# A change to a kernel

A Trainium2 kernel in raw Bass. Each change is traced through the code before it is run; then its result is given, and at the end why.

## The inputs

From the reference program:

~~~python
D_MODEL = 1024
BATCH = 1
SEQ = 512
DEPTH = 2
CHUNK = 64
EPS = 1e-6
N_EVEN = (DEPTH + 1) // 2
N_ODD = DEPTH // 2
A_WIDTH = 512
A_BLOCKS = 8
A_BLOCK = A_WIDTH // A_BLOCKS
CONV_WIDTH = 4
RG_C = 8.0
B_HEADS = 8
B_HEAD_DIM = 64
B_WIDTH = B_HEADS * B_HEAD_DIM
LEFT_CHUNKS = 8
BAND = LEFT_CHUNKS + 1
REL_CLIP = 256
AB_IN = 2 * A_WIDTH + 3 * B_WIDTH
AB_MIX = A_WIDTH + B_WIDTH
C_HEADS = 8
C_DK = 128
C_DV = 128
C_WIDTH = C_HEADS * C_DK
C_IN = 2 * C_HEADS * C_DK + 2 * C_HEADS * C_DV
N_GROUPS = 4
EXPERTS_PER_GROUP = 8
N_EXPERTS = N_GROUPS * EXPERTS_PER_GROUP
TOP_K = 2
D_EXPERT = 512
MOE_BLOCK = 128
kernel_name = "hybrid_rglru_chunkattn_hgrn2_hmoe"
_drawn_inputs = setup_inputs
def setup_inputs(seed: int = 0) -> dict:
    key = jax.random.key(seed)
    ks = jax.random.split(key, 24)
    def nrm(k, shape, scale):
        return jax.random.normal(k, shape, jnp.float32) * scale
    u = jax.random.uniform(ks[11], (N_EVEN, A_WIDTH), jnp.float32, minval=0.9, maxval=0.999)
    log_a = jnp.log(u) / RG_C
    rg_lambda = log_a - jnp.log(-jnp.expm1(log_a))
    return {
        "x": nrm(ks[0], (BATCH, SEQ, D_MODEL), 1.0),
        "norm_mix_g": 1.0 + nrm(ks[1], (DEPTH, D_MODEL), 0.02),
        "norm_ffn_g": 1.0 + nrm(ks[2], (DEPTH, D_MODEL), 0.02),
        "norm_final_g": 1.0 + nrm(ks[3], (D_MODEL,), 0.02),
        "ab_w_in": nrm(ks[4], (N_EVEN, D_MODEL, AB_IN), D_MODEL ** -0.5),
        "ab_conv_w": nrm(ks[5], (N_EVEN, CONV_WIDTH, A_WIDTH), CONV_WIDTH ** -0.5),
        "ab_conv_b": nrm(ks[6], (N_EVEN, A_WIDTH), 0.01),
        "rg_w_a": nrm(ks[7], (N_EVEN, A_BLOCKS, A_BLOCK, A_BLOCK), A_BLOCK ** -0.5),
        "rg_b_a": nrm(ks[8], (N_EVEN, A_WIDTH), 0.01),
        "rg_w_x": nrm(ks[9], (N_EVEN, A_BLOCKS, A_BLOCK, A_BLOCK), A_BLOCK ** -0.5),
        "rg_b_x": nrm(ks[10], (N_EVEN, A_WIDTH), 0.01),
        "rg_lambda": rg_lambda,
        "attn_rel_bias": nrm(ks[12], (N_EVEN, B_HEADS, 2 * REL_CLIP + 1), 0.1),
        "ab_w_out": nrm(ks[13], (N_EVEN, AB_MIX, D_MODEL), AB_MIX ** -0.5),
        "c_w_in": nrm(ks[14], (N_ODD, D_MODEL, C_IN), D_MODEL ** -0.5),
        "c_lb_logits": nrm(ks[15], (N_ODD + 1, C_WIDTH), 0.5),
        "c_norm_g": 1.0 + nrm(ks[16], (N_ODD, C_HEADS * C_DV), 0.02),
        "c_w_out": nrm(ks[17], (N_ODD, C_HEADS * C_DV, D_MODEL), (C_HEADS * C_DV) ** -0.5),
        "moe_router_group": nrm(ks[18], (DEPTH, D_MODEL, N_GROUPS), D_MODEL ** -0.5),
        "moe_router_expert": nrm(ks[19], (DEPTH, D_MODEL, N_EXPERTS), D_MODEL ** -0.5),
        "moe_w_gate": nrm(ks[20], (DEPTH, N_EXPERTS, D_MODEL, D_EXPERT), D_MODEL ** -0.5),
        "moe_w_up": nrm(ks[21], (DEPTH, N_EXPERTS, D_MODEL, D_EXPERT), D_MODEL ** -0.5),
        "moe_w_down": nrm(ks[22], (DEPTH, N_EXPERTS, D_EXPERT, D_MODEL), D_EXPERT ** -0.5),
    }
def setup_inputs(seed=0):
    import zlib
    import numpy as np
    out = dict(_drawn_inputs(seed))
    spreads = {}
    factors = {'norm_final_g': 8.991, 'rg_b_a': 22.563, 'rg_b_x': 5.039, 'c_norm_g': 3.296}
    for name, (base, spread) in spreads.items():
        noise = np.random.default_rng([zlib.crc32(name.encode()), seed]).standard_normal(out[name].shape)
        drawn = base * np.exp(spread * noise) if base else spread * noise
        out[name] = __import__('jax').numpy.asarray(drawn.astype(out[name].dtype))
    for name, factor in factors.items():
        out[name] = (out[name] * factor).astype(out[name].dtype)
    return out
~~~

## The kernel

This version passes the check below. Parts that the changes do not touch are left out, as marked.

~~~python
from contextlib import ExitStack
import numpy as np
import concourse.bass as bass
from concourse import mybir
ALU = mybir.AluOpType
ACT = mybir.ActivationFunctionType
AX = mybir.AxisListType
F32 = mybir.dt.float32
U32 = mybir.dt.uint32
I32 = mybir.dt.int32
P = 128
D = 1024
T = 512
NT = T // P
NC = D // P
# ... lines 16 to 21 left out
LEVELS = 7
NG, NPG = 4, 8
NE = NG * NPG
F = 512
FC = F // P
CAP = 64
# ... lines 28 to 39 left out
class Steps:
    def __init__(self, eng, sem):
        self.eng, self.sem, self.base, self.n = eng, sem, 0, 0
    def then(self, ins):
        self.n += 1
        ins.then_inc(self.sem, 1)
        self.eng.wait_ge(self.sem, self.base + self.n)
def trunk(nc, x, cols, final_g, ab_w_in, rg_w_a, rg_w_x, bias_rev, ab_w_out, c_w_in, c_w_out, router,
          w_gate, w_up, w_down, out, phases=4):
    with ExitStack() as ctx:
        def sb(name, shape, dt=F32):
            return ctx.enter_context(nc.sbuf_tensor("sb_" + name, shape, dt))
        def sem(name):
            return ctx.enter_context(nc.semaphore(name))
        h = sb("h", [P, NT, D])
        xh = sb("xh", [P, NT, D])
        xT = sb("xT", [P, NC, T])
        ident = sb("ident", [P, P])
        tri = sb("tri", [P, P])
        ones = sb("ones", [P, P])
        iota = sb("iota", [P, CAP])
# ... lines 61 to 74 left out
        xi = sb("xi", [CAP, NE], U32)
        ri = sb("ri", [CAP, NE], U32)
        gi = [sb(f"gi{j}", [CAP, 1], U32) for j in range(2)]
# ... lines 78 to 89 left out
        xg_d = [nc.dram_tensor(f"norm_rows{l}", [T, D], F32).ap() for l in range(2)]
        bias_d = nc.dram_tensor("bias_rows", [HEADS_B, 640], F32).ap()
        ps = [ctx.enter_context(nc.psum_tensor(f"ps{b}", [P, 512], F32)) for b in range(8)]
        at, o = {}, 0
# ... lines 94 to 98 left out
        def carve(base, sizes):
# ... lines 100 to 109 left out
            assert pos <= base.shape[1], (pos, base.shape)
# ... lines 111 to 116 left out
        m0.update(carve(flat(xh), [("xa", (4, T + 4))]))
# ... lines 118 to 121 left out
                            ("rs", (T,))])
        m1.update(carve(flat(xh), [("y", (8, T))]))
        me = carve(scr[:], [("rows", (4, D)), ("xgT", (2, NC * CAP)), ("hT", (FC * CAP,)), ("silu", (2, F)),
                            ("hrow", (F,)), ("lg", (NT, NG + NE)), ("em", (NT, NE)), ("key", (NT, NE)),
# ... lines 126 to 132 stand in the diff
        ring_in = {(r, s): sem(f"ring_in_{r}{s}") for r in "ab" for s in range(3)}
        x_in = [sem(f"x_in{t}") for t in range(NT)]
        vec_in, diag_in, router_in, final_in = (sem(n) for n in ("vec_in", "diag_in", "router_in", "final_in"))
        rtab_in, rtab_full, rtab_out, strip_ready = (sem(n) for n in ("rtab_in", "rtab_full", "rtab_out",
                                                                      "strip_ready"))
        strip_in = [sem(f"strip_in{j}") for j in range(2)]
        made, dve_made, diag_zero, eps_made = (sem(n) for n in ("made", "dve_made", "diag_zero", "eps_made"))
        dve_step, pool_step = sem("dve_step"), sem("pool_step")
        lam_exp, cl_ready, lb_in, lb_exp, lb_ready = (sem(n) for n in ("lam_exp", "cl_ready", "lb_in", "lb_exp",
                                                                       "lb_ready"))
        lam_in = sem("lam_in")
        ss_ready, std_ready, rstd_ready, xh_ready, h_ready = (sem(n) for n in ("ss_ready", "std_ready", "rstd_ready",
                                                                               "xh_ready", "h_ready"))
        out_ready, out_stored = sem("out_ready"), sem("out_stored")
        xc_ready, rg_x, rg_a, rg_t, rg_m2, rg_m, gelu_in, gelu_t, ya_ready = (
            sem(n) for n in ("xc_ready", "rg_x", "rg_a", "rg_t", "rg_m2", "rg_m", "gelu_in", "gelu_t", "ya_ready"))
        score_max, prob_exp, prob_ready = sem("score_max"), sem("prob_exp"), sem("prob_ready")
        (f_ready, kk_ready, lf_ready, b_ready, sgg_ready, e_sub, e_exp, qk_ready, eb_ready, dl_sub, dl_exp, qe_ready,
         kh_ready, osq_ready, rs_ready, y_ready) = (
# ... lines 152 to 159 stand in the diff
        moving = sem("moving")
# ... lines 161 to 167 stand in the diff
        ov = [{k: sem(f"more{l}_{k}") for k in ("w", "pe", "dve", "act", "idx", "gather", "scatter", "tab", "tabpe",
# ... lines 169 to 175 stand in the diff
                for half in range(2):
                    bk.add(("xt", n, t, half), (2 * t + half) % (6 if n % 2 else 8))
        def plan_out(l):
            for nb in range(2):
                for t in range(NT):
                    bk.add(("out", l, t, nb), (nb * 4 + t + (6, 0)[l]) % 8)
        def plan_moe(l):
            bk.add(("lgT", l), 6)
            bk.add(("lg", l), 7)
# ... lines 185 to 191 stand in the diff
            for m in range(4):
                bk.add((name, m), first + m)
        for m in range(4):
# ... lines 195 to 228 left out
        def wait_full(eng, job):
            b, n = bk.jobs[job]
            eng.wait_ge(filled[b], n + 1)
        def wait_drained(eng, job):
            b, n = bk.jobs[job]
            eng.wait_ge(drained[b], n + 1)
        def drains(ins, job):
            ins.then_inc(drained[bk.jobs[job][0]], 1)
        def bank(job):
            return ps[bk.jobs[job][0]]
# ... lines 239 to 261 left out
        def _(sp):
# ... lines 263 to 265 left out
            def w0_load(i):
# ... lines 267 to 269 left out
                sp.dma_start(wblock(r, s, NC), src.rearrange("(c p) n -> p c n", p=P)).then_inc(ring_in[(r, s)], 16)
# ... lines 271 to 297 left out
            def expert_load(l, e, j, first):
                r = exp_ring(j)
                srcs = [w[l, bass.ds(e, 1)].rearrange("a (c p) n -> p (a c) n", p=P) for w in (w_gate, w_up, w_down)]
                for s, b in enumerate((BG, BG, BY)):
                    if not first:
                        sp.wait_ge(filled[b], e + (moe_base[l][b] - 1))
                    sp.dma_start(wblock(r, s, (NC, NC, FC)[s]), srcs[s]).then_inc(ring_in[(r, s)], 16)
# ... lines 305 to 346 left out
            for t in range(NT):
                sp.wait_ge(out_ready, t + 1)
                sp.dma_start(out[0, t * P:(t + 1) * P, :], xh[:, t, :]).then_inc(out_stored, 16)
            sp.wait_ge(out_stored, 16 * NT)
        @block.tensor
        def _(pe):
            def opens(job):
                b, n = bk.jobs[job]
                if n > 0:
                    pe.wait_ge(drained[b], n)
                return ps[b]
            def fills(ins, job):
                ins.then_inc(filled[bk.jobs[job][0]], 1)
            def turn_rows(n, tiles=range(NT)):
                for t in tiles:
                    pe.wait_ge(xh_ready, n * NT + t + 1)
                    for half in range(2):
                        job = ("xt", n, t, half)
                        dst = opens(job)
                        for c in range(4):
                            mm = nc.tensor.transpose(dst[:, c * P:(c + 1) * P],
# ... lines 368 to 373 left out
            def out_part(l, block, y, t, nb, c):
# ... lines 375 to 379 left out
                mm = nc.tensor.matmul(bank(job)[:], y[:, c, t * P:(t + 1) * P], wblock(r, s, NC)[:, c, :],
# ... lines 381 to 388 left out
            def proj0(i, name):
# ... lines 390 to 392 left out
                for m in range(4):
                    job = (name, m)
                    dst = opens(job)
                    for c in range(NC):
# ... lines 397 to 400 left out
                        mm = nc.tensor.matmul(dst[:], a, b, start=(c == 0), stop=(c == NC - 1))
# ... lines 402 to 412 left out
            def turn_probs(n):
# ... lines 414 to 416 left out
                for kt in range(i + 1):
                    mm = nc.tensor.transpose(dst[:, kt * P:(kt + 1) * P], m0["s"][:, n % 3, kt * P:(kt + 1) * P],
                                             ident[:])
                fills(mm, ("T", n))
            def values(n):
# ... lines 422 to 428 left out
                for kt in range(i + 1):
                    mm = nc.tensor.matmul(dst[lo:lo + 64, 0:P], m0["v"][:, kt, hd * 64:(hd + 1) * 64],
# ... lines 431 to 463 left out
                    out_part(0, w0_in[5], m0["y"], t, 0, c)
                if n >= 2:
                    values(n - 2)
# ... lines 467 to 481 stand in the diff
                    for s in range(2):
                        mm = nc.tensor.matmul(ps[BG][64 * s:64 * s + CAP, :], me["xgT"][:, j, c * CAP:(c + 1) * CAP],
                                              wblock(r, s, NC)[:, c, :], start=(c == 0), stop=(c == NC - 1))
                return mm
            def turn_hidden():
                for c in range(FC):
                    mm = nc.tensor.transpose(ps[BH][:, c * CAP:(c + 1) * CAP], me["hrow"][0:CAP, c * P:(c + 1) * P],
                                             ident[0:CAP, 0:CAP])
                return mm
            def down(r):
                for c in range(FC):
                    for z in range(2):
                        mm = nc.tensor.matmul(ps[BY][64 * z:64 * z + CAP, :], me["hT"][:, c * CAP:(c + 1) * CAP],
# ... lines 495 to 513 stand in the diff
                down(r).then_inc(filled[BY], 1)
            def more_blocks(l):
                pe.wait_ge(flag_ready, l + 1)
                more = pe.value_load(flag[0:1, l:l + 1], min_val=0, max_val=1)
                o, per_e = ov[l], BLOCKS - 1
                with pe.If(more > 0):
                    pe.wait_ge(drained[BY], moe_base[l][BY] + NE)
                    pe.sem_inc(o["pe"], 1)
                    with pe.Fori(0, per_e) as b:
                        pe.wait_ge(o["tab"], b * 2 + 1)
                        for i in range(2 * NT):
                            mm = nc.tensor.matmul(ps[6][0:CAP, 0:NE], me["A"][:, i // NT, i % NT, :],
                                                  me["B"][:, i // NT, i % NT, :], start=(i == 0), stop=(i == 2 * NT - 1))
                        mm.then_inc(o["tabpe"], 1)
                    with pe.Fori(0, NE) as e:
                        with pe.Fori(0, per_e) as b:
                            n = e * per_e + b
# ... lines 531 to 537 stand in the diff
                            pe.sem_inc(turning, 1)
                            turn_hidden().then_inc(o["pe"], 1)
                            pe.wait_ge(o["dve"], n * 4 + 3)
                            down("a").then_inc(o["pe"], 1)
            def moe(l):
# ... lines 543 to 545 left out
                dst = opens(("lgT", l))
                for t in range(NT):
# ... lines 548 to 550 left out
                    for c in range(NC):
                        mm = nc.tensor.matmul(dst[0:NG + NE, t * P:(t + 1) * P], rt[:, l, c, :],
                                              xT[:, c, t * P:(t + 1) * P], start=(c == 0), stop=(c == NC - 1))
                fills(mm, ("lgT", l))
                wait_drained(pe, ("lgT", l))
                dst = opens(("lg", l))
                for t in range(NT):
                    mm = nc.tensor.transpose(dst[:, t * 64:t * 64 + NG + NE], me["lgT"][0:NG + NE, t * P:(t + 1) * P],
                                             ident[0:NG + NE, 0:NG + NE])
                fills(mm, ("lg", l))
                pe.wait_ge(one_hot, l + 1)
                dst = opens(("pos", l))
                nc.tensor.matmul(dst[:, 0:NT * NE], tri[:], me["M"].rearrange("p t n -> p (t n)"),
                                 start=True, stop=False)
                nc.tensor.matmul(dst[:, NE:NT * NE], ones[:], me["Msum"][:, 0:NT - 1, :].rearrange("p t n -> p (t n)"),
                                 start=False, stop=True)
                mm = nc.tensor.matmul(dst[:, 256:256 + NE], ones[:], me["Msum"][:, NT - 1, :], start=True, stop=True)
                fills(mm, ("pos", l))
                pe.wait_ge(slots_hot, l + 1)
                dst = opens(("tab", l))
                for i in range(2 * NT):
# ... lines 572 to 583 stand in the diff
                r, s, n = w1_in[H]
                if k == 0:
                    pe.wait_ge(ring_in[(r, s)], 16 * n)
                w = rings[r][:, s, :].rearrange("p (c k n) -> p c k n", c=NC, k=4)
                dst = opens(("c", H, k))
                if k == 2:
                    for t in range(NT):
                        for c in range(NC):
                            mm = nc.tensor.matmul(dst[:, t * P:(t + 1) * P], xT[:, c, t * P:(t + 1) * P], w[:, c, k, :],
                                                  start=(c == 0), stop=(c == NC - 1))
                else:
                    for c in range(NC):
                        mm = nc.tensor.matmul(dst[:], w[:, c, k, :], xT[:, c, :], start=(c == 0), stop=(c == NC - 1))
                fills(mm, ("c", H, k))
            def level(H, L):
# ... lines 599 to 606 left out
                for j in range(NT):
                    sl = slice(j * P, (j + 1) * P)
                    mm = nc.tensor.matmul(dst[:, sl], a[:, sl], b[:, sl], start=True, stop=True)
                fills(mm, ("lev", H, L))
            def turn_keys(H):
                pe.wait_ge(kh_ready, H + 1)
                dst = opens(("khT", H))
                for j in range(NT - 1):
                    mm = nc.tensor.transpose(dst[:, j * P:(j + 1) * P], m1["dl"][:, j, :], ident[:])
                fills(mm, ("khT", H))
            def chunk_states(H):
# ... lines 618 to 620 left out
                for j in range(NT - 1):
                    sl = slice(j * P, (j + 1) * P)
                    mm = nc.tensor.matmul(dst[:, sl], m1["kh"][:, j, :], m1["v"][:, H % 2, sl], start=True, stop=True)
                fills(mm, ("dst", H))
            def head_out(H):
# ... lines 626 to 629 left out
                for j in range(NT):
                    sl = slice(j * P, (j + 1) * P)
                    mm = nc.tensor.matmul(dst[:, sl], m1["v"][:, H % 2, sl], m1["attn"][:, H % 2, sl],
                                          start=True, stop=(j == 0))
                    if j > 0:
                        mm = nc.tensor.matmul(dst[:, sl], m1["st"][:, H % 2, (j - 1) * P:j * P], m1["qe"][:, H % 2, sl],
# ... lines 636 to 666 left out
        def _(act):
            A = nc.scalar.activation
            def norm(n):
                squares = [xh[:, t, :] for t in range(NT)] if n != 3 else [me["fin_g"]] * NT
                if n > 0:
                    A(warm[:], eps_t[:], ACT.Sqrt).then_inc(act_step, 1)
                for t in range(NT):
# ... lines 674 to 681 left out
                        act.wait_ge(eps_made, 1)
                    if n == 3 and t > 0:
                        act.wait_ge(ss_ready, n * NT + t)
                    A(squares[t], h[:, t, :], ACT.Square, accum_out=ss[:, n, t:t + 1]).then_inc(ss_ready, 1)
# ... lines 686 to 696 stand in the diff
            act.wait_ge(lb_in, 2)
            A(lbt[:, 2:4, :], lbt[:, 0:2, :], ACT.Exp).then_inc(lb_exp, 1)
            for m in range(4):
                wait_full(act, ("xa", m))
                drains(A(m0["xa"][:, m, 3:3 + T], bank(("xa", m))[:], ACT.Copy), ("xa", m))
            for m in range(4):
                wait_full(act, ("ga", m))
                drains(A(m0["ga"][:, m, :], bank(("ga", m))[:], ACT.Copy), ("ga", m))
            for m in range(4):
                for name, dst, b in (("ra", "r", "b_a"), ("ix", "i", "b_x")):
                    wait_full(act, (name, m))
                    drains(A(m0[dst][:, m, :], bank((name, m))[:], ACT.Sigmoid, bias=at[b][:, m:m + 1]), (name, m))
            act.wait_ge(cl_ready, 2)
            for m in range(4):
                wait_drained(act, ("ra", m))
                A(m0["a"][:, m, :], m0["r"][:, m, :], ACT.Exp, scale=cl[:, 0, m:m + 1]).then_inc(rg_a, 1)
            act.wait_ge(rg_a, 4)
            for m in range(4):
                A(m0["r"][:, m, :], m0["r"][:, m, :], ACT.Tanh, scale=cl[:, 1, m:m + 1]).then_inc(rg_t, 1)
            act.wait_ge(gelu_in, 1)
            A(m0["xa"][:, :, 0:T], m0["xa"][:, :, 0:T], ACT.Tanh, scale=GELU_B).then_inc(gelu_t, 1)
            for m in range(4):
                wait_full(act, ("k", m))
                drains(A(m0["k"][:, m, :], bank(("k", m))[:], ACT.Copy), ("k", m))
            act.wait_ge(rg_m2, 1)
            A(m0["xc"], m0["xc"], ACT.Sqrt).then_inc(rg_m, 1)
            for m in range(4):
                wait_full(act, ("v", m))
                drains(A(m0["v"][:, m, :], bank(("v", m))[:], ACT.Copy), ("v", m))
            for n in range(NA + 1):
                if n < NA:
                    N = (n % NT + 1) * P
                    act.wait_ge(score_max, n + 1)
                    A(m0["s"][:, n % 3, 0:N], m0["s"][:, n % 3, 0:N], ACT.Exp, bias=m0["nmx"][:, n:n + 1],
                      accum_out=m0["sum"][:, n:n + 1]).then_inc(prob_exp, 1)
                if n >= 1:
                    q = n - 1
                    N = (q % NT + 1) * P
                    wait_full(act, ("T", q))
# ... lines 736 to 747 stand in the diff
                A(me["rows"][0:CAP, 2 + j, 0:512], ps[BY][0:CAP, :], ACT.Copy).then_inc(half_out, 1)
            def more_blocks(l):
                act.wait_ge(flag_ready, l + 1)
# ... lines 751 to 756 stand in the diff
                        act.wait_ge(o["pe"], n * 4 + 5)
                        A(me["rows"][0:CAP, 2, 0:512], ps[BY][0:CAP, :], ACT.Copy).then_inc(o["act"], 1)
            def moe(l):
                norm(2 * l + 1)
# ... lines 761 to 771 stand in the diff
                for j in range(2):
                    act.wait_ge(scattered[j], 16 * (SCATTER_BASE + NE // 2))
                act.wait_ge(ov_done, l + 1)
# ... lines 775 to 780 left out
            def exp_level(G, L):
                act.wait_ge(e_sub, G * LEVELS + L)
                A(m1["e"][:, L % 2, :], m1["e"][:, L % 2, :], ACT.Exp).then_inc(e_exp, 1)
            for H in range(HEADS_C + 2):
                new, G, O = H < HEADS_C, H - 1, H - 2
                core, outp = 0 <= G < HEADS_C, O >= 0
                if core:
# ... lines 788 to 793 left out
                    A(m1["eb"], m1["b"][:, G % 2, :], ACT.Exp).then_inc(eb_ready, 1)
                    act.wait_ge(dl_sub, G + 1)
                    A(m1["dl"], m1["dl"], ACT.Exp).then_inc(dl_exp, 1)
                if new:
# ... lines 798 to 801 left out
                    drains(A(m1["f"], bank(("c", H, 0))[:], ACT.Sigmoid), ("c", H, 0))
                if outp:
# ... lines 804 to 806 left out
                    A(m1["sq"], bank(("o", O))[:], ACT.Square).then_inc(osq_ready, 1)
# ... lines 808 to 810 left out
                if new:
# ... lines 812 to 814 left out
                    A(m1["b"][:, H % 2, :], m1["f"], ACT.Ln).then_inc(lf_ready, 1)
                if outp:
# ... lines 817 to 819 left out
                    drains(A(m1["rs"], bank(("osum", O))[:], ACT.Ln, bias=eps_t[:, 0:1], scale=1.0 / P), ("osum", O))
                    wait_drained(act, ("osum", O))
                    A(m1["rs"], m1["rs"], ACT.Exp, scale=-0.5).then_inc(rs_ready, 1)
                if core:
# ... lines 824 to 826 left out
                    drains(A(m1["kh"].rearrange("p a b -> p (a b)"), bank(("khT", G))[:, 0:3 * P], ACT.Copy), ("khT", G))
                    exp_level(G, 5)
                    exp_level(G, 6)
                if new:
                    wait_full(act, ("c", H, 2))
                    drains(A(m1["v"][:, H % 2, :], bank(("c", H, 2))[:], ACT.Copy), ("c", H, 2))
                if core:
                    exp_level(G, 7)
                if new:
# ... lines 836 to 840 left out
                    drains(A(m1["q"][:, H % 2, :], bank(("c", H, 1))[:], ACT.Silu), ("c", H, 1))
                    wait_full(act, ("c", H, 3))
                    drains(A(m1["sg"][:, H % 2, :], bank(("c", H, 3))[:], ACT.Silu), ("c", H, 3))
# ... lines 844 to 846 left out
        def _(pool):
# ... lines 848 to 860 left out
            g.iota(gkey[:], [[-1, NG]], base=NG, channel_multiplier=0, allow_small_or_imprecise_dtypes=True
                   ).then_inc(made, 1)
            g.iota(ekey[:], [[-1, NE]], base=NE, channel_multiplier=0, allow_small_or_imprecise_dtypes=True
                   ).then_inc(made, 1)
            g.iota(tokval[:], [[T, 2], [P, NT]], base=1, channel_multiplier=1,
# ... lines 866 to 868 left out
            for L in range(1, LEVELS + 1):
# ... lines 870 to 875 left out
                st.then(g.affine_select(out=w, in_=w, compare_op=ALU.is_ge, fill=0.0, base=0,
                                        pattern=[[-2 * m, nb], [0, m]], channel_multiplier=1))
                ins = g.affine_select(out=w, in_=w, compare_op=ALU.is_gt, fill=0.0, base=m,
                                      pattern=[[2 * m, nb], [0, m]], channel_multiplier=-1)
                if L < LEVELS:
# ... lines 881 to 891 stand in the diff
                                     in_=me["rows"][0:CAP, 2 + j, :], in_offset=None,
# ... lines 893 to 923 stand in the diff
                step(1, 0, 1)
                with pool.Fori(1, NE // 2 - 1) as i:
                    step(i * 2, i, 0)
                    step(i * 2 + 1, i, 1)
                step(NE - 2, NE // 2 - 1, 0, ahead=False)
                step(NE - 1, NE // 2 - 1, 1, ahead=False)
# ... lines 930 to 932 left out
                pool.sem_inc(ov_done, 1)
            def more_blocks(l):
                pool.wait_ge(flag_ready, l + 1)
                more = pool.value_load(flag[0:1, l:l + 1], min_val=0, max_val=1)
                o, per_e = ov[l], BLOCKS - 1
# ... lines 938 to 943 stand in the diff
                            col = b * NE + e
                            g.tensor_copy(gi[0][:], xio[:, bass.ds(col, 1)]).then_inc(o["idx"], 1)
                            g.tensor_copy(si[0][:], rio[:, bass.ds(col, 1)]).then_inc(o["idx"], 1)
                            pool.wait_ge(o["idx"], n * 2 + 2)
                            pool.sem_inc(moving, 1)
                            g.indirect_dma_start(out=me["rows"][0:CAP, 0, :], out_offset=None, in_=xg_d[l],
                                                 in_offset=bass.IndirectOffsetOnAxis(ap=gi[0][:, 0:1], axis=0),
                                                 bounds_check=T - 1, oob_is_err=False).then_inc(o["gather"], 16)
                            pool.wait_ge(o["dve"], n * 4 + 4)
                            pool.sem_inc(moving, 1)
                            g.indirect_dma_start(out=y_d[l],
                                                 out_offset=bass.IndirectOffsetOnAxis(ap=si[0][:, 0:1], axis=0),
                                                 in_=me["rows"][0:CAP, 2, :], in_offset=None,
                                                 bounds_check=2 * T - 1, oob_is_err=False).then_inc(o["scatter"], 16)
                            pool.wait_ge(o["scatter"], n * 16 + 16)
                            pool.sem_inc(moving, 1)
# ... lines 960 to 1008 left out
        def _(dve):
# ... lines 1010 to 1014 left out
            def norm_rows(n, t):
# ... lines 1016 to 1018 left out
                v.tensor_scalar(xh[:, t, :], h[:, t, :], rstd[:, n, t:t + 1], None, ALU.mult).then_inc(xh_ready, 1)
# ... lines 1020 to 1028 left out
            def add_out(l, nb, t):
# ... lines 1030 to 1032 left out
                drains(v.tensor_tensor(hh, bank(job)[:], hh, ALU.add), job)
# ... lines 1034 to 1127 left out
            for n in range(NA + 3):
                if n < NA:
# ... lines 1130 to 1137 left out
                    drains(v.tensor_tensor_reduce(m0["s"][:, n % 3, 0:N], bank(("S", n))[:, 0:N],
# ... lines 1139 to 1160 left out
            def route(l):
                lg, em, key, M0, M1, M = (me[k] for k in ("lg", "em", "key", "M0", "M1", "M"))
# ... lines 1163 to 1169 left out
                wait_full(dve, ("lgT", l))
                drains(v.tensor_copy(me["lgT"][0:NG + NE, :], bank(("lgT", l))[0:NG + NE, :]), ("lgT", l))
                wait_full(dve, job)
                drains(v.tensor_copy(lg, bank(job)[:, 0:256].rearrange("p (t n) -> p t n", t=NT)[:, :, 0:NG + NE]), job)
# ... lines 1174 to 1201 left out
                st.then(v.tensor_tensor(M, M0, M1, ALU.add))
                Ms = me["Msum"]
                v.tensor_copy(Ms[:, 0, :], M[:, 0, :])
                v.tensor_tensor(Ms[:, 2, :], M[:, 1, :], M[:, 2, :], ALU.add)
                st.then(v.tensor_tensor(Ms[:, 1, :], M[:, 0, :], M[:, 1, :], ALU.add))
                v.tensor_tensor(Ms[:, 3, :], Ms[:, 2, :], M[:, 3, :], ALU.add)
                st.then(v.tensor_tensor(Ms[:, 2, :], Ms[:, 2, :], M[:, 0, :], ALU.add))
                v.tensor_tensor(Ms[:, 3, :], Ms[:, 3, :], M[:, 0, :], ALU.add).then_inc(one_hot, 1)
                st.then(v.tensor_tensor(ex[:, :, 0:NG], lg[:, :, 0:NG], one(wt(0), NG), ALU.subtract))
                v.tensor_tensor(ex[:, :, NG], wt(3), wt(2), ALU.subtract).then_inc(route_in, 1)
                job = ("pos", l)
                for k, Mk in ((0, M0), (1, M1)):
                    if k == 0:
                        wait_full(dve, job)
                    st.then(v.tensor_tensor(em, bank(job)[:, 0:NT * NE].rearrange("p (t n) -> p t n", t=NT), Mk, ALU.mult))
                    st.then(v.tensor_reduce(pos[:, k, :], em, AX.X, ALU.add))
                for k, Mk in ((0, M0), (1, M1)):
                    st.then(v.tensor_tensor(me["B"][:, k, :, :], Mk, one(tokval[:, k, :], NE), ALU.mult))
                    ins = v.tensor_tensor(me["A"][:, k, :, :], row(iota, CAP), one(pos[:, k, :], CAP), ALU.is_equal)
                    if k == 0:
# ... lines 1222 to 1227 stand in the diff
                job = ("tab", l)
                wait_full(dve, job)
                tab = me["tab"][0:CAP, :, :]
                drains(v.tensor_copy(tab[:, 0, :], bank(job)[0:CAP, 0:NE]), job)
                wait_drained(dve, job)
                st.then(v.tensor_scalar(tab[:, 1, :], tab[:, 0, :], 0.0, OFF, ALU.is_equal, ALU.mult))
# ... lines 1234 to 1236 left out
                v.tensor_copy(ri[:], tab[:, 1, :]).then_inc(table_ready, 1)
                v.tensor_tensor(xi[:], tab[:, 1, :], tab[:, 2, :], ALU.add).then_inc(table_ready, 1)
                dve.wait_ge(route_exp, l + 1)
# ... lines 1240 to 1242 left out
                st.then(v.reciprocal(gates[:, 0, :], wt(6)))
                st.then(v.tensor_tensor(gates[:, 1, :], gates[:, 0, :], ex[:, :, NG], ALU.mult))
            def times_gain(l, dst):
# ... lines 1246 to 1267 stand in the diff
                v.tensor_copy(me["hT"], ps[BH][:, 0:FC * CAP]).then_inc(drained[BH], 1)
                dve.wait_ge(half_out, e + (l * NE + 1))
                if not (isinstance(k, int) and k == 0):
                    dve.wait_ge(scattered[j], k * 16 + 16 * l * (NE // 2))
                v.tensor_copy(me["rows"][0:CAP, 2 + j, 512:1024], ps[BY][64:128, :]).then_inc(drained[BY], 1)
            def more_blocks(l):
                dve.wait_ge(flag_ready, l + 1)
# ... lines 1275 to 1277 left out
                with dve.If(more > 0):
                    dve.wait_ge(o["pe"], 1)
                    tab = me["tab"][0:CAP, :, :]
                    with dve.Fori(0, per_e) as b:
                        so = Steps(dve, s2)
                        so.base = b * 5
                        so.then(v.tensor_scalar(iota[:], iota[:], float(CAP), None, ALU.add))
                        for k in range(2):
                            ins = v.tensor_tensor(me["A"][:, k, :, :], iota[:].unsqueeze(1).broadcast_to([P, NT, CAP]),
                                                  me["pos"][:, k, :].unsqueeze(2).broadcast_to([P, NT, CAP]),
                                                  ALU.is_equal)
# ... lines 1289 to 1299 left out
                    v.tensor_scalar(iota[:], iota[:], -float(CAP * per_e), None, ALU.add).then_inc(s2, 1)
                    dve.wait_ge(s2, per_e * 5 + 1)
                    with dve.Fori(0, NE * per_e) as n:
                        dve.wait_ge(o["pe"], n * 4 + 2)
                        times_gain(l, me["xgT"][:, 0, :]).then_inc(o["dve"], 1)
# ... lines 1305 to 1307 left out
                        v.tensor_copy(me["hT"], ps[BH][:, 0:FC * CAP]).then_inc(o["dve"], 1)
                        dve.wait_ge(o["act"], n * 2 + 2)
                        v.tensor_copy(me["rows"][0:CAP, 2, 512:1024], ps[BY][64:128, :]).then_inc(o["dve"], 1)
# ... lines 1311 to 1316 left out
            def final(t):
                norm_col(4, t)
                dve.wait_ge(rstd_ready, 4 * NT + t + 1)
                dve.wait_ge(final_in, 16)
                v.scalar_tensor_tensor(out=xh[:, t, :], in0=h[:, t, :], scalar=rstd[:, 4, t:t + 1], in1=me["fin_g"],
# ... lines 1322 to 1335 stand in the diff
                        combine(l, t)
                    if 1 <= t <= NT:
                        if l == 0:
# ... lines 1339 to 1350 left out
            def sub_level(G, L):
# ... lines 1352 to 1358 left out
                last = G * LEVELS + L - 2 if L > 2 else G * LEVELS + (0 if L == 1 else -1)
                if last > 0:
                    dve.wait_ge(qk_ready, last)
                v.tensor_tensor(e[:, :, 0:m], mid, b[:, :, 0:m], ALU.subtract)
                v.tensor_tensor(e[:, :, m:2 * m], b[:, :, m:2 * m], mid, ALU.subtract).then_inc(e_sub, 1)
            def take_level(G, L):
# ... lines 1365 to 1368 left out
                if L == 0:
                    if G >= 2:
                        wait_full(dve, ("o", G - 2))
                    drains(v.tensor_tensor(dst, src, ident[:].unsqueeze(1).broadcast_to([P, NT, P]), ALU.mult), job)
                else:
                    wait_drained(dve, ("lev", G, L - 1))
                    drains(v.copy_predicated(dst, masks[:, L - 1, :].bitcast(U32).unsqueeze(1).broadcast_to([P, NT, P]), src), job)
            for H in range(HEADS_C + 2):
# ... lines 1377 to 1400 left out
                if outp:
                    dve.wait_ge(rs_ready, O + 1)
                    wait_full(dve, ("o", O))
                    drains(v.tensor_tensor(m1["rs"], bank(("o", O))[:], m1["rs"], ALU.mult), ("o", O))
# ... lines 1405 to 1465 left out
~~~

## The check

Each version is built for the chip and then run in the instruction-level simulator with its race detector on. The run must end, and the outputs must be finite and agree with the reference within bounds. A version can fail by a data race, a semaphore race, a deadlock, NaN or inf, wrong values, a read of memory that it has not written, or a refusal by the build. The simulator fills memory that was never written with NaN and refuses most reads of bytes that still belong to an earlier tile.

## Change 1, to the kernel above

~~~diff
--- before.py
+++ after.py
@@ -126,7 +126,8 @@
                             ("M0", (NT, NE)), ("M1", (NT, NE)), ("M", (NT, NE)), ("pos", (2, NT)),
                             ("A", (2, NT, CAP)), ("B", (2, NT, NE)), ("g4", (NT, NG)), ("goh", (NT, NG)),
                             ("ex", (NT, 5)), ("tab", (3, NE)), ("w", (12, NT)), ("fin_g", (D,)),
-                            ("lgT", (T,)), ("Msum", (NT, NE))])
+                            ("lgT", (T,)), ("Msum", (NT, NE)),
+                            ("sel", (2, NT * CAP)), ("picked", (512,)), ("slots", (NT, NE)), ("slot", (2, NT))])
         yrows = flat(ring_b)[:, 0:2 * NT * D].rearrange("p (a d) -> p a d", d=D)
         filled = [sem(f"filled{b}") for b in range(8)]
         drained = [sem(f"drained{b}") for b in range(8)]
@@ -152,8 +153,8 @@
             sem(n) for n in ("f_ready", "kk_ready", "lf_ready", "b_ready", "sgg_ready", "e_sub", "e_exp", "qk_ready",
                              "eb_ready", "dl_sub", "dl_exp", "qe_ready", "kh_ready", "osq_ready", "rs_ready",
                              "y_ready"))
-        (xh_stored, route_in, route_exp, one_hot, slots_hot, table_ready, flag_ready) = (
-            sem(n) for n in ("xh_stored", "route_in", "route_exp", "one_hot", "slots_hot", "table_ready",
+        (route_in, route_exp, one_hot, slots_hot, table_ready, flag_ready) = (
+            sem(n) for n in ("route_in", "route_exp", "one_hot", "slots_hot", "table_ready",
                              "flag_ready"))
         pool_rows = sem("pool_rows")
         ov_done = sem("more_done")
@@ -161,7 +162,8 @@
         turning = sem("turning")
         silu_ready, half_out = sem("silu_ready"), sem("half_out")
         idx_copied = sem("idx_copied")
-        gathered = [sem(f"gathered{j}") for j in range(2)]
+        xh_stored = [sem(f"xh_stored{l}") for l in range(2)]
+        col_ready, sel_ready = sem("col_ready"), sem("sel_ready")
         scattered = [sem(f"scattered{j}") for j in range(2)]
         yrow_in = [sem(f"yrow_in{t}") for t in range(NT)]
         rsum_ready, act_step = sem("rsum_ready"), sem("act_step")
@@ -169,7 +171,7 @@
                                                 "step")} for l in range(2)]
         bk = Banks(8)
         moe_base = []
-        BX, BG, BH, BY = 0, 1, 2, 3
+        BX, BG, BH, BY, BR = 0, 1, 2, 3, 4
         NA = HEADS_B * NT
         def plan_norm(n):
             for t in range(NT):
@@ -185,7 +187,7 @@
             bk.add(("pos", l), 7)
             bk.add(("tab", l), 6)
             moe_base.append(list(bk.uses))
-            for b in (BX, BG, BH, BY):
+            for b in (BX, BG, BH, BY, BR):
                 bk.uses[b] += NE
         plan_norm(0)
         for name, first in (("xa", 0), ("ga", 4), ("q", 0)):
@@ -467,15 +469,26 @@
             for n in (NA - 2, NA - 1):
                 wait_drained(pe, ("O", n))
             out_proj(0, w0_in[5:7], m0["y"], [7, 7, 0, 0])
-            def rows_in(l, e, k, j):
-                pe.wait_ge(gathered[j], k * 16 + 16 * (l * (NE // 2) + 1))
+            def pick_rows(l, e, j):
+                pe.wait_ge(sel_ready, e + (l * NE + 1))
+                pe.wait_ge(drained[BR], e + moe_base[l][BR])
+                pe.sem_inc(turning, 1)
+                for t in range(NT):
+                    for z in range(2):
+                        mm = nc.tensor.matmul(ps[BR][64 * z:64 * z + CAP, :], me["sel"][:, j, t * CAP:(t + 1) * CAP],
+                                              xh[:, t, z * 512:(z + 1) * 512], start=(t == 0), stop=(t == NT - 1))
+                mm.then_inc(filled[BR], 1)
+            def turn_picked(l, e):
+                pe.wait_ge(drained[BR], e + (moe_base[l][BR] + 1))
                 pe.wait_ge(drained[BX], e + moe_base[l][BX])
                 pe.sem_inc(turning, 1)
-                turn_in(j).then_inc(filled[BX], 1)
-            def turn_in(j):
+                for c in range(4):
+                    mm = nc.tensor.transpose(ps[BX][:, c * P:(c + 1) * P], me["picked"][:, c * P:(c + 1) * P], ident[:])
+                mm.then_inc(filled[BX], 1)
+            def turn_in():
                 for c in range(NC):
                     mm = nc.tensor.transpose(ps[BX][:, c * CAP:(c + 1) * CAP],
-                                             me["rows"][0:CAP, j, c * P:(c + 1) * P], ident[0:CAP, 0:CAP])
+                                             me["rows"][0:CAP, 0, c * P:(c + 1) * P], ident[0:CAP, 0:CAP])
                 return mm
             def gate_up(r, j):
                 for c in range(NC):
@@ -495,19 +508,21 @@
                                               wblock(r, 2, FC)[:, c, z * 512:(z + 1) * 512],
                                               start=(c == 0), stop=(c == FC - 1))
                 return mm
-            def expert(l, e, k, j, last=False):
+            def expert(l, e, k, j, ahead=2):
                 base, r = moe_base[l], exp_ring(j)
                 pe.wait_ge(drained[BX], e + (base[BX] + 1))
                 for s in range(2):
                     pe.wait_ge(ring_in[(r, s)], k * 16 + 16 * (e_loads[l][(r, s)] + 1))
                 pe.wait_ge(drained[BG], e + base[BG])
                 gate_up(r, j).then_inc(filled[BG], 1)
-                if not last:
-                    rows_in(l, e + 1, k + j, 1 - j)
+                if ahead >= 1:
+                    turn_picked(l, e + 1)
                 pe.wait_ge(drained[BG], e + (base[BG] + 1))
                 pe.wait_ge(drained[BH], e + base[BH])
                 pe.sem_inc(turning, 1)
                 turn_hidden().then_inc(filled[BH], 1)
+                if ahead >= 2:
+                    pick_rows(l, e + 2, j)
                 pe.wait_ge(ring_in[(r, 2)], k * 16 + 16 * (e_loads[l][(r, 2)] + 1))
                 pe.wait_ge(drained[BH], e + (base[BH] + 1))
                 pe.wait_ge(drained[BY], e + base[BY])
@@ -531,7 +546,7 @@
                             pe.wait_ge(o["w"], e * 48 + 48)
                             pe.wait_ge(o["gather"], n * 16 + 16)
                             pe.sem_inc(turning, 1)
-                            turn_in(0).then_inc(o["pe"], 1)
+                            turn_in().then_inc(o["pe"], 1)
                             pe.wait_ge(o["dve"], n * 4 + 1)
                             gate_up("a", 0).then_inc(o["pe"], 1)
                             pe.wait_ge(o["dve"], n * 4 + 2)
@@ -572,12 +587,16 @@
                     mm = nc.tensor.matmul(dst[0:CAP, 0:NE], me["A"][:, i // NT, i % NT, :],
                                           me["B"][:, i // NT, i % NT, :], start=(i == 0), stop=(i == 2 * NT - 1))
                 fills(mm, ("tab", l))
-                rows_in(l, 0, 0, 0)
+                pick_rows(l, 0, 0)
+                turn_picked(l, 0)
+                pick_rows(l, 1, 1)
                 expert(l, 0, 0, 0)
-                with pe.Fori(0, NE // 2 - 1) as i:
+                with pe.Fori(0, NE // 2 - 2) as i:
                     expert(l, i * 2 + 1, i, 1)
                     expert(l, i * 2 + 2, i + 1, 0)
-                expert(l, NE - 1, NE // 2 - 1, 1, last=True)
+                expert(l, NE - 3, NE // 2 - 2, 1)
+                expert(l, NE - 2, NE // 2 - 1, 0, ahead=1)
+                expert(l, NE - 1, NE // 2 - 1, 1, ahead=0)
                 more_blocks(l)
             moe(0)
             def proj1(H, k):
@@ -686,11 +705,6 @@
                     act.wait_ge(ss_ready, n * NT + t + 1)
                     A(std[:, n, t:t + 1], ss[:, n, t:t + 1], ACT.Sqrt, bias=eps_t[:, 0:1], scale=1.0 / D
                       ).then_inc(std_ready, 1)
-                if n % 2 == 1:
-                    l = n // 2
-                    for t in range(NT):
-                        act.wait_ge(xh_ready, n * NT + t + 1)
-                        act.dma_start(xg_d[l][t * P:(t + 1) * P, :], xh[:, t, :]).then_inc(xh_stored, 16)
             norm(0)
             act.wait_ge(lam_in, 1)
             A(lamt[:, 1, :], lamt[:, 0, :], ACT.Exp, scale=-1.0).then_inc(lam_exp, 1)
@@ -736,12 +750,20 @@
                     if q >= 2:
                         wait_full(act, ("O", q - 2))
                     drains(A(m0["pt"][:, q % 2, 0:N], bank(("T", q))[:, 0:N], ACT.Copy), ("T", q))
-            def act_expert(l, e, k, j):
+            def picked(l, e):
+                base = moe_base[l]
+                act.wait_ge(filled[BR], e + (base[BR] + 1))
+                if not (isinstance(e, int) and e == 0):
+                    act.wait_ge(filled[BX], e + base[BX])
+                A(me["picked"], ps[BR][:], ACT.Copy).then_inc(drained[BR], 1)
+            def act_expert(l, e, k, j, ahead=True):
                 base = moe_base[l]
                 act.wait_ge(filled[BG], e + (base[BG] + 1))
                 if not (isinstance(e, int) and e < 2):
                     act.wait_ge(drained[BG], e + (base[BG] - 1))
                 A(me["silu"][64:128, j, :], ps[BG][0:CAP, :], ACT.Silu).then_inc(silu_ready, 1)
+                if ahead:
+                    picked(l, e + 2)
                 act.wait_ge(filled[BY], e + (base[BY] + 1))
                 if not (isinstance(k, int) and k == 0):
                     act.wait_ge(scattered[j], k * 16 + 16 * l * (NE // 2))
@@ -751,6 +773,8 @@
                 more = act.value_load(flag[0:1, l:l + 1], min_val=0, max_val=1)
                 o = ov[l]
                 with act.If(more > 0):
+                    for t in range(NT):
+                        act.dma_start(xg_d[l][t * P:(t + 1) * P, :], xh[:, t, :]).then_inc(xh_stored[l], 16)
                     with act.Fori(0, NE * (BLOCKS - 1)) as n:
                         act.wait_ge(o["pe"], n * 4 + 3)
                         A(me["silu"][64:128, 0, :], ps[BG][0:CAP, :], ACT.Silu).then_inc(o["act"], 1)
@@ -761,11 +785,15 @@
                 act.wait_ge(route_in, l + 1)
                 A(me["ex"], me["ex"], ACT.Exp).then_inc(route_exp, 1)
                 SCATTER_BASE = l * (NE // 2)
+                picked(l, 0)
+                picked(l, 1)
                 act_expert(l, 0, 0, 0)
                 act_expert(l, 1, 0, 1)
-                with act.Fori(1, NE // 2) as i:
+                with act.Fori(1, NE // 2 - 1) as i:
                     act_expert(l, i * 2, i, 0)
                     act_expert(l, i * 2 + 1, i, 1)
+                act_expert(l, NE - 2, NE // 2 - 1, 0, ahead=False)
+                act_expert(l, NE - 1, NE // 2 - 1, 1, ahead=False)
                 more_blocks(l)
                 if l == 1:
                     act.dma_start(me["fin_g"], final_g[None, :].broadcast_to([P, D])).then_inc(final_in, 16)
@@ -881,11 +909,6 @@
                     st.then(ins)
                 else:
                     ins.then_inc(made, 1)
-            def gather_rows(l, j):
-                pool.sem_inc(moving, 1)
-                g.indirect_dma_start(out=me["rows"][0:CAP, j, :], out_offset=None, in_=xg_d[l],
-                                     in_offset=bass.IndirectOffsetOnAxis(ap=gi[j][:, 0:1], axis=0),
-                                     bounds_check=T - 1, oob_is_err=False).then_inc(gathered[j], 16)
             def scatter_rows(l, j):
                 pool.sem_inc(moving, 1)
                 g.indirect_dma_start(out=y_d[l], out_offset=bass.IndirectOffsetOnAxis(ap=si[j][:, 0:1], axis=0),
@@ -893,31 +916,25 @@
                                      bounds_check=2 * T - 1, oob_is_err=False).then_inc(scattered[j], 16)
             def moe(l):
                 base = moe_base[l]
-                IC = l * 2 * NE
                 for n in (0, 1):
                     wait_full(pool, ("out", l, NT - 1, n))
-                g.memset(me["rows"][0:CAP, 0:2, :], 0.0).then_inc(pool_rows, 1)
-                pool.wait_ge(pool_rows, l + 1)
+                g.memset(me["rows"][0:CAP, 0, :], 0.0).then_inc(pool_rows, 1)
                 pool.wait_ge(table_ready, l * 2 + 2)
-                pool.wait_ge(xh_stored, 16 * NT * (l + 1))
+                def slots_of(e, j):
+                    g.tensor_copy(me["slot"][:, j, :], me["slots"][:, :, bass.ds(e, 1)].rearrange("p t a -> p (t a)")
+                                  ).then_inc(col_ready, 1)
                 for e in range(2):
-                    g.tensor_copy(gi[e][:], xi[:, e:e + 1]).then_inc(idx_copied, 1)
-                    pool.wait_ge(idx_copied, IC + e + 1)
-                    gather_rows(l, e)
+                    slots_of(e, e)
                 def step(e, k, j, ahead=True):
-                    c = e * 2 + (IC + 2)
                     if ahead:
-                        pool.wait_ge(filled[BX], e + (base[BX] + 1))
-                        pool.wait_ge(gathered[j], k * 16 + 16 * (l * (NE // 2) + 1))
-                        g.tensor_copy(gi[j][:], xi[:, bass.ds(e + 2, 1)]).then_inc(idx_copied, 1)
-                        pool.wait_ge(idx_copied, c + 1)
-                        gather_rows(l, j)
+                        pool.wait_ge(sel_ready, e + (l * NE + 1))
+                        slots_of(e + 2, j)
                     if not (isinstance(k, int) and k == 0):
                         pool.wait_ge(scattered[j], k * 16 + 16 * (l * (NE // 2)))
                     elif l > 0:
                         pool.wait_ge(scattered[j], 16 * l * (NE // 2))
                     g.tensor_copy(si[j][:], ri[:, bass.ds(e, 1)]).then_inc(idx_copied, 1)
-                    pool.wait_ge(idx_copied, (c + 2) if ahead else (e + (IC + NE + 1)))
+                    pool.wait_ge(idx_copied, e + (l * NE + 1))
                     pool.wait_ge(drained[BY], e + (base[BY] + 1))
                     scatter_rows(l, j)
                 step(0, 0, 0)
@@ -938,6 +955,8 @@
                 with pool.If(more > 0):
                     pool.wait_ge(o["pe"], 1)
                     pool.wait_ge(o["tab"], 2 * per_e)
+                    pool.wait_ge(pool_rows, l + 1)
+                    pool.wait_ge(xh_stored[l], 16 * NT)
                     with pool.Fori(0, NE) as e:
                         with pool.Fori(0, per_e) as b:
                             n = e * per_e + b
@@ -1222,6 +1241,9 @@
                         st.then(ins)
                     else:
                         ins.then_inc(slots_hot, 1)
+                st.then(v.scalar_tensor_tensor(out=me["slots"], in0=bank(job)[:, 0:NT * NE].rearrange(
+                    "p (t n) -> p t n", t=NT), scalar=1.0, in1=M, op0=ALU.add, op1=ALU.mult))
+                st.then(v.tensor_scalar(me["slots"], me["slots"], -1.0, None, ALU.add))
                 drains(v.tensor_reduce(w[:, 5, 0:1], bank(job)[:, 256:256 + NE], AX.X, ALU.max), job)
                 wait_drained(dve, job)
                 v.tensor_scalar(flag[:, l:l + 1], w[:, 5, 0:1], CAP + 0.5, None, ALU.is_gt).then_inc(flag_ready, 1)
@@ -1246,22 +1268,35 @@
                 g8 = at["ffn_g"][:, l * NC:(l + 1) * NC].unsqueeze(2).broadcast_to([P, NC, CAP])
                 return v.tensor_tensor(dst.rearrange("p (c t) -> p c t", c=NC),
                                        ps[BX][:].rearrange("p (c t) -> p c t", c=NC), g8, ALU.mult)
+            def select(l, e, j):
+                dve.wait_ge(col_ready, e + (l * NE + 1))
+                if not (isinstance(e, int) and e < 2):
+                    dve.wait_ge(filled[BR], e + (moe_base[l][BR] - 1))
+                v.tensor_tensor(me["sel"][:, j, :].rearrange("p (t s) -> p t s", t=NT),
+                                iota[:].unsqueeze(1).broadcast_to([P, NT, CAP]),
+                                me["slot"][:, j, :].unsqueeze(2).broadcast_to([P, NT, CAP]), ALU.is_equal
+                                ).then_inc(sel_ready, 1)
             def turned(l, e, j):
                 base = moe_base[l]
                 dve.wait_ge(filled[BX], e + (base[BX] + 1))
                 if not (isinstance(e, int) and e < 2):
                     dve.wait_ge(filled[BG], e + (base[BG] - 1))
-                times_gain(l, me["xgT"][:, j, :]).then_inc(drained[BX], 1)
+                g8 = at["ffn_g"][:, l * NC:(l + 1) * NC].rearrange("p (z c) -> p c z", z=2)
+                v.tensor_tensor(me["xgT"][:, j, :].rearrange("p (z c t) -> p c z t", z=2, c=4),
+                                ps[BX][:].rearrange("p (c z t) -> p c z t", c=4, z=2),
+                                g8.unsqueeze(3).broadcast_to([P, 4, 2, CAP]), ALU.mult).then_inc(drained[BX], 1)
             def hidden_rows(j):
                 return v.tensor_tensor(me["hrow"][0:CAP, :], me["silu"][64:128, j, :], ps[BG][64:128, :], ALU.mult)
-            def dve_expert(l, e, k, j, last=False):
+            def dve_expert(l, e, k, j, ahead=2):
                 base = moe_base[l]
                 dve.wait_ge(silu_ready, e + (l * NE + 1))
                 if not (isinstance(e, int) and e == 0):
                     dve.wait_ge(filled[BH], e + base[BH])
                 hidden_rows(j).then_inc(drained[BG], 1)
-                if not last:
+                if ahead >= 1:
                     turned(l, e + 1, 1 - j)
+                if ahead >= 2:
+                    select(l, e + 2, j)
                 dve.wait_ge(filled[BH], e + (base[BH] + 1))
                 if not (isinstance(e, int) and e == 0):
                     dve.wait_ge(filled[BY], e + base[BY])
@@ -1322,14 +1357,16 @@
                                        op0=ALU.mult, op1=ALU.mult).then_inc(out_ready, 1)
             def moe(l):
                 route(l)
+                for e in range(2):
+                    select(l, e, e)
                 turned(l, 0, 0)
                 dve_expert(l, 0, 0, 0)
                 dve_expert(l, 1, 0, 1)
                 with dve.Fori(1, NE // 2 - 1) as i:
                     dve_expert(l, i * 2, i, 0)
                     dve_expert(l, i * 2 + 1, i, 1)
-                dve_expert(l, NE - 2, NE // 2 - 1, 0)
-                dve_expert(l, NE - 1, NE // 2 - 1, 1, last=True)
+                dve_expert(l, NE - 2, NE // 2 - 1, 0, ahead=1)
+                dve_expert(l, NE - 1, NE // 2 - 1, 1, ahead=0)
                 more_blocks(l)
                 for t in range(NT + 2):
                     if t < NT:
~~~

### Trace

1. The hunks in order.
 - `me` gains `sel`, `picked`, `slots` and `slot`.
 - `xh_stored` becomes one semaphore per layer; `gathered` goes; `col_ready` and `sel_ready` arrive.
 - `BR = 4` is a new bank, with `NE` uses counted per layer.
 - PE: `pick_rows` and `turn_picked` replace `rows_in`; `turn_in` serves only `more_blocks`; `expert` takes `ahead`; the loop is shortened.
 - ACT: the `xg_d` stores move into the `If`; `picked` is added.
 - Pool: the gathers go; `slots_of` is added; the `idx_copied` counts change; the waits on `pool_rows` and `xh_stored[l]` move into the `If`.
 - DVE: `slots` is computed in `route`; `select` is added; `turned` gets a new layout; the tails change.

2. Space. The growth is 512+512+128+8 = 1160 floats, 4640 bytes, at the end of `me`, so older offsets stay. `me` goes from 10332 to 11492 floats. The widths of `scr`, `m0` and `m1` are in lines left out, so the total cannot be formed. Semaphores grow by one net.

3. Is the selection the right gather? `slots` = (pos+1)*M - 1, from the `pos` bank and `M`. An unrouted token gets -1, a routed one its position, and `A` already compares that position with `iota`. `select` gives `sel[p, t*64+s] = (iota[s] == slot[p,t])`. The matmul over four t adds `sel.T @ xh[:, t, half]`, which is [64, 512] per half. Position 64 or more matches nothing and is left to `more_blocks`. An empty slot gives a zero row, and the scatter still skips it through `OFF` in `ri`. The numbers hold.

4. Does the PSUM accumulation in BR hold? z=0 writes partitions 0-63, z=1 writes 64-127, interleaved, each with `start=(t == 0)`. The Trainium skill's PSUM page says a first matmul clears bits only in the bank's quadrants it writes, so the halves do not disturb each other. Each output is 512 fp32, one bank.

5. Layout after the transpose. `picked` has partition z*64+s and column c*128+p. BX then holds column c*128+z*64+s on partition p, for feature z*512+c*128+p. `turned` reads BX as (c z t), writes xgT as (z c t), and takes the gain at z*4+c. `gate_up` reads chunk z*4+c. These agree. Only one input is in PSUM. The three free dimensions match across operands. `times_gain` with the old layout remains for `turn_in`, which keeps that layout.

6. First trips, base taken as 0. Pool copies slots 0 and 1 after `table_ready`; DVE `select` 0 and 1 raise `sel_ready` to 2. PE pick 0 fills BR to 1. ACT `picked(0)` drains BR to 1. PE turn 0 waits BR 1 and BX 0, and fills BX to 1. PE pick 1 waits BR 1. ACT `picked(1)` waits `filled[BR]` 2 and `filled[BX]` 1, so `picked` is not overwritten before turn 0 reads it. DVE `turned(0)` drains BX to 1, and `gate_up` 0 runs.
 Expert 0: turn 1 needs BR 2 and BX 1, both available. DVE `turned(1)` follows, then `select(2)`, which needs `col_ready` 3. Pool step 0 supplies it after `sel_ready` 1. PE pick 2 comes after `turn_hidden` and needs `sel_ready` 3 and BR 2. ACT `picked(2)`, after silu 0, waits `filled[BR]` 3 and `filled[BX]` 2. Then `down` 0. No cycle shows.

7. Middle trip, e = 10. Could `select(12)` and Pool block each other? Pool step 10 starts after step 9 issues its scatter, which needs `drained[BY]` 10, raised by DVE at the end of `dve_expert(9)`. DVE reaches `select(12)` only later, so `col_ready` 13 arrives. `select(12)` also waits `filled[BR]` 11, which is pick 10 finished with sel slot 0. `slots_of(12, 0)` waits `sel_ready` 11, which is select 10 finished with slot 0. Both WAR hazards are covered.

8. Last trips. PE: loop i = 0..13 runs experts 1..28 and picks to 30; expert 29 picks 31; expert 30 turns 31; expert 31 does neither. ACT: i = 1..14 runs 2..29, copying up to 31. DVE: 2..29 selects up to 31; 30 turns 31. Pool: 2..29 copies slot 31. Each makes 32 per layer, so BR's filled and drained equal the `NE` counted. The k and j of experts 29, 30 and 31 are (14,1), (15,0), (15,1). `idx_copied` reaches e+1+32l after step e, the value waited for.

9. Who overwrites `xh` while PE picks? ACT `norm(2)` squares write it after ACT has waited BR's fill for expert 31. DVE's `final` and later norms follow the BX fill 31, which PE issues after pick 31; the skill's TensorE page says matmuls complete in program order. PE waited on `xh_ready` in `turn_rows`, before pick 0. Inside the `If`, ACT's stores are covered through the BR fills, and Pool waits `xh_stored[l]` 64 before gathering and before `ov_done`.

10. Removed waits. Pool no longer waits for its memset of row 0 unless overflow occurs. Could later writers of that memory meet it? Pool then issues `slots_of`, whose `col_ready` DVE waits on. Each Q7 core is strict FIFO and completion needs all eight, so a later completion covers the memset. Row 1 has no reader left. The memset's waits on the `out` fills remain in front of it.

11. Aliasing of the new tail with `m0` and `m1`. DVE writes `slots` after `pos` fills, after all `out` jobs; `slot`, `sel` and `picked` follow that chain. Layer 1's reuse of the memory follows `combine`. In layer 1, `slots` is rewritten after DVE waited `col_ready` 32.

12. Operand forms. `"p t a -> p (t a)"` groups a size-one dimension inside stride 32; whether the builder merges it is not shown, so no finding rests on it. Pool touches only SBUF here.

13. Weighing. No fault was found. The riskiest new access is ACT's rewrite of the single `picked` buffer while PE transposes it, closed by `act.wait_ge(filled[BX], e + base[BX])`. The unseen `scr` width and the grouping in step 12 are what remains. The forecast is a pass.

Verdict before the run: it passes the check (chance of passing: 82 in 100).

### Result

The version passed the check.

## Why change 1 passed

A near version failed with a data race:

~~~text
PsumBankConflict: PSUM bank conflict (core 0): PE WRITE(ps0) and the earlier PE WRITE(ps0) both use PSUM bank 0, partitions 0-31, and nothing orders them: the earlier instruction is PE instruction #547 and engine PE is only synchronized with PE instructions through #543. PSUM collision: two Tensor Engine matmuls from different row tiles (stationary operands at SBUF partitions 0 and 64, tiling mode 64x128) write the same PSUM bank quadrant (partitions 0-127 and 0-127) without ordering. The PE array runs different row tiles of one tiling mode concurrently; on trn2 this is NRT error 1004 (PSUM_COLLISION) at 4 or more fp32 columns per matmul and silently wrong sums at 1-2 columns.
[cut]
~~~

From that version to this one:

~~~diff
--- before.py
+++ after.py
@@ -483,8 +483,6 @@
                 pe.wait_ge(drained[BX], e + moe_base[l][BX])
                 pe.sem_inc(turning, 1)
-                for c in range(NC):
-                    z, o = c // 4, c % 4 * P
-                    mm = nc.tensor.transpose(ps[BX][:, c * CAP:(c + 1) * CAP], me["picked"][64 * z:64 * z + CAP, o:o + P],
-                                             ident[64 * z:64 * z + CAP, 64 * z:64 * z + CAP])
+                for c in range(4):
+                    mm = nc.tensor.transpose(ps[BX][:, c * P:(c + 1) * P], me["picked"][:, c * P:(c + 1) * P], ident[:])
                 mm.then_inc(filled[BX], 1)
             def turn_in():
@@ -1284,5 +1282,8 @@
                 if not (isinstance(e, int) and e < 2):
                     dve.wait_ge(filled[BG], e + (base[BG] - 1))
-                times_gain(l, me["xgT"][:, j, :]).then_inc(drained[BX], 1)
+                g8 = at["ffn_g"][:, l * NC:(l + 1) * NC].rearrange("p (z c) -> p c z", z=2)
+                v.tensor_tensor(me["xgT"][:, j, :].rearrange("p (z c t) -> p c z t", z=2, c=4),
+                                ps[BX][:].rearrange("p (c z t) -> p c z t", c=4, z=2),
+                                g8.unsqueeze(3).broadcast_to([P, 4, 2, CAP]), ALU.mult).then_inc(drained[BX], 1)
             def hidden_rows(j):
                 return v.tensor_tensor(me["hrow"][0:CAP, :], me["silu"][64:128, j, :], ps[BG][64:128, :], ALU.mult)
~~~

The easiest place to break was turning `picked`, whose halves sit at partitions 0-63 and 64-127. The near version transposed each half separately from `me["picked"][64 * z:64 * z + CAP, o:o + P]` with `ident` cut at the same rows. Those transposes come from two row tiles, and each writes all 128 partitions of `ps[BX]`, bank 0. Its message states this: stationary operands at partitions 0 and 64, mode 64x128, both writing `ps0`. The pair is likely the last z=0 and the first z=1 transpose.

The rule is in the message and on the PSUM page: different row tiles of one tiling mode can run concurrently and may not write one PSUM bank quadrant without ordering. In-order completion is no fence.

Here each of four transposes takes `me["picked"][:, c * P:(c + 1) * P]` with the whole `ident[:]`: 128 rows, one row tile, so no pair remains. Columns then run (c z t), and `turned` restores (z c t) with the gain index z*4+c.

`pick_rows` writes two partition halves of `ps[BR]` from 128-row operands: column tiles on disjoint partitions, which the PSUM page allows. Reuse of `picked` is held by `act.wait_ge(filled[BX], e + base[BX])`. The chip was not run.

The trace in hindsight. The forecast was right. The trace reached a pass without the check that separates the two versions: step 5 verified the layout of the four transposes, and step 4 the accumulation bits of `pick_rows`, but no step asked which row tiles write one bank. Step 13 named the rewrite of `picked`; its line does close that risk, but the near run failed elsewhere. Recounts agree: 10332 plus 1160 floats, and 32 picks, turns and selects per layer. Step 2 rested on the unseen `scr` width and step 12 left the `"p t a -> p (t a)"` grouping open; the pass settles both for the build and the simulator.

To carry over. When a change transposes or multiplies operands that start at different SBUF partitions, check whether different row tiles write one PSUM bank with nothing ordering them; a full 128-row operand leaves only one row tile.
